# A change to a kernel

A Trainium2 kernel in raw Bass. Each change is traced through the code before it is run; then its result is given, and at the end why.

## The inputs

From the reference program:

~~~python
D_MODEL = 1024
BATCH = 1
SEQ = 512
DEPTH = 1
SSD_EXPAND = 2
SSD_D_INNER = SSD_EXPAND * D_MODEL
SSD_HEAD_DIM = 64
SSD_N_HEADS = SSD_D_INNER // SSD_HEAD_DIM
SSD_N_GROUPS = 4
SSD_HEADS_PER_GROUP = SSD_N_HEADS // SSD_N_GROUPS
SSD_D_STATE = 128
SSD_CONV_WIDTH = 4
SSD_CHUNK = 128
SSD_CONV_DIM = SSD_D_INNER + 2 * SSD_N_GROUPS * SSD_D_STATE
DT_MIN = 1e-3
DT_MAX = 1e-1
SC_WIDTH = D_MODEL
SC_CONV_WIDTH = 3
N_BRANCHES = 2
D_FF = 2816
FFN_CONV_WIDTH = 3
EPS = 1e-6
IN_SPLIT_SIZES = (SSD_D_INNER, SSD_CONV_DIM, SSD_N_HEADS,
                  SC_WIDTH, SC_WIDTH, SC_WIDTH, N_BRANCHES * D_MODEL)
D_IN_PROJ = sum(IN_SPLIT_SIZES)
HEAD_DIM = 64
MIX_WIDTH = D_MODEL
FOURIER_WIDTH = MIX_WIDTH // 2
ATTN_WIDTH = MIX_WIDTH - FOURIER_WIDTH
N_FOURIER_GROUPS = FOURIER_WIDTH // HEAD_DIM
N_SLOTS = ATTN_WIDTH // HEAD_DIM
DILATED_CONFIGS = ((128, 1), (512, 4), (2048, 16))
N_CFG = len(DILATED_CONFIGS)
N_ATTN_HEADS = N_SLOTS * N_CFG
NORM_EPS = 1e-6
def setup_inputs(seed=0):
    out = dict(first_inputs(seed))
    for name, value in second_inputs(seed + 1).items():
        if name != "x":
            out[name + "_2"] = value
    return out
def setup_inputs(seed=0):
    import zlib
    import numpy as np
    out = dict(_drawn_inputs(seed))
    spreads = {}
    factors = {'mix_post_g': 3.247,
     'ssd_conv_b': 8.0,
     'ssd_d': 4.335,
     'ssd_norm_g': 5.893,
     'ffn_pre_g': 2.853,
     'ffn_post_g': 3.795,
     'ffn_conv_b': 6.899,
     'norm_w_2': 6.819,
     'q_norm_w_2': 8.0,
     'k_norm_w_2': 8.0}
    for name, (base, spread) in spreads.items():
        noise = np.random.default_rng([zlib.crc32(name.encode()), seed]).standard_normal(out[name].shape)
        drawn = base * np.exp(spread * noise) if base else spread * noise
        out[name] = __import__('jax').numpy.asarray(drawn.astype(out[name].dtype))
    for name, factor in factors.items():
        out[name] = (out[name] * factor).astype(out[name].dtype)
    return out
~~~

## The kernel

This version passes the check below. Parts that the changes do not touch are left out, as marked.

~~~python
from contextlib import ExitStack
import numpy as np
import concourse.bass as bass
from concourse import mybir
ALU = mybir.AluOpType
ACT = mybir.ActivationFunctionType
AX = mybir.AxisListType
F32 = mybir.dt.float32
F32R = mybir.dt.float32r
P = 128
S = 512
NT = S // P
D = 1024
DB = D // P
KT = 8
UW = KT * P
EPS = 1e-6
SSD_HEADS, HEADS_G, GROUPS, HP, NSTATE = 32, 8, 4, 64, 128
FF_PAIRS = 2816 // P
CFG = 3
MASKED = -1e33
# ... lines 22 to 24 left out
U_MIX = U_NEXT + (GROUPS - 1) * N_GRP
N_MIX = 4 + 3 * DB
U_WO = U_MIX + N_MIX
U_UP = U_WO + DB
U_DOWN = U_UP + 2 * FF_PAIRS
U_ATT = U_DOWN + FF_PAIRS
N_ATT = 12
U_OUT = U_ATT + 4 * N_ATT
U_LAST = U_OUT + DB
UNITS = U_LAST + 1
R_UP = 1
R_ATT = R_UP + 2 * FF_PAIRS
E_GRP = 1
E_MIX = E_GRP + GROUPS * 6
E_UP = E_MIX + 3 * DB
E_ATT = E_UP + 2 * FF_PAIRS
E_OUT = E_ATT + 4 * N_ATT
UNIT_BANKS = (0, 1, 3)
# ... lines 43 to 49 stand in the diff
           ("ssd_g", 16), ("sc_w", DB * 3), ("ffn_w", 2 * FF_PAIRS * 4), ("qk_w", 24), ("dt_bias", 1),
           ("a_log", SSD_HEADS)]
COL = {}
_at = 0
for _n, _w in _widths:
# ... lines 55 to 57 left out
def build(nc, arrays):
    with ExitStack() as ctx:
        KB = 1024
        names = set()
        def at(name, offset, shape, dt=F32):
            assert name not in names
            names.add(name)
            n = 4
            for s in shape[1:]:
                n *= s
            assert BASE + offset + n <= 229344, (name, offset, n)
            return nc.alloc_sbuf_tensor_at(name, shape, dt, offset=BASE + offset)
        def area(offset, end):
# ... lines 71 to 93 left out
        w_hi = keep("w_hi", [P, 2, UW], F32R)
        w_lo = keep("w_lo", [P, 2, UW], F32R)
        H_AT = keep.end()
        h_hi = keep("h_hi", [P, DB, S], F32R)
        h_lo = keep("h_lo", [P, DB, S], F32R)
        FREE = keep.end()
# ... lines 100 to 122 left out
        ada_acc = at("ada_acc", FREE + 124 * KB, [P, D])
        g = area(FREE + 128 * KB + 128, FREE + 136 * KB + 256)
# ... lines 125 to 131 left out
        g = area(FREE + 32 * KB, FREE + 112 * KB)
# ... lines 133 to 136 left out
        hf = at("hf", FREE + 4 * KB, [P, 2, S])
        junk = at("junk", FREE, [P, D])
        g = area(FREE + 32 * KB, END)
        mix_hi = g("mix_hi", [P, DB, S], F32R)
        mix_lo = g("mix_lo", [P, DB, S], F32R)
        sc_hi = g("sc_hi", [P, DB, S], F32R)
        sc_lo = g("sc_lo", [P, DB, S], F32R)
        gts = g("gts", [P, 2, 3, S])
        mixf = g("mixf", [P, 2, S])
# ... lines 146 to 153 stand in the diff
        g = area(FREE + 16 * KB, GG_AT)
        fcv = g("fcv", [P, 4, S])
        af = g("af", [P, 2, S])
        act_hi = g("act_hi", [P, FF_PAIRS, S], F32R)
        act_lo = g("act_lo", [P, FF_PAIRS, S], F32R)
        g = area(FREE, END)
        yo_hi = g("yo_hi", [P, DB, S], F32R)
        yo_lo = g("yo_lo", [P, DB, S], F32R)
        dft = g("dft", [P, 2, NT, S // 2])
# ... lines 163 to 173 stand in the diff
        qsq_hi = g("qsq_hi", [P, S], F32R)
        qsq_lo = g("qsq_lo", [P, S], F32R)
        head_r = g("head_r", [P, P], F32R)
        qrt = g("qrt", [P, 3, S])
# ... lines 178 to 187 left out
        x_res = at("x_res", H_AT, [P, NT, D])
        ps = ctx.enter_context(nc.psum_tensor("ps", [P, 8, S], F32))
        acs_dram = nc.dram_tensor("acs_dram", (SSD_HEADS, S), F32, kind="Internal").ap()
        x2_dram = nc.dram_tensor("x2_dram", (P, NT, D), F32, kind="Internal").ap()
        raw_landed = [sem(f"raw_landed{i}") for i in range(4)]
        split_hi = sem("split_hi")
        split_done = sem("split_done")
        units_done = sem("units_done")
        half_done = sem("half_done")
        evacuated = sem("evacuated")
# ... lines 198 to 244 left out
        mix_steps = sem("mix_steps")
# ... lines 246 to 251 left out
        n1, n2 = norm_sems(1), norm_sems(2)
# ... lines 253 to 255 left out
        ffn_taps = sem("ffn_taps")
# ... lines 257 to 259 left out
        x2_stored = sem("x2_stored")
        att_in = sem("att_in")
# ... lines 262 to 297 left out
        start_at_one = [group_root, chunk_steps, state_steps, mod_ready, gate_steps, biased,
                        pt_ready, decays, sc_steps, y_done, mix_steps, attended, ada_steps, units_done,
# ... lines 300 to 310 left out
            return t.rearrange("p (h c) -> p h c", h=HEADS_G)
        def permuted(t):
            return t.rearrange("p (r i) -> p i r", r=NT)
        def natural(t):
# ... lines 315 to 326 stand in the diff
            return isinstance(p, int) and p == 0
        block = ctx.enter_context(nc.Block())
        @block.sync
        def _(sp):
# ... lines 331 to 333 left out
            sp.dma_start(tab[:], arrays["table"]).then_inc(tab_in, 16)
            sp.dma_start(x_tok[:], arrays["x"]).then_inc(x_in, 16)
            for k in range(8):
                sp.dma_start(ada0[:, k], arrays["ada"][k]).then_inc(ada0_in[k], 16)
            for k in range(8):
                sp.wait_ge(ada0_steps, k + 1)
                sp.dma_start(ada0[:, k], arrays["ada"][8 + k]).then_inc(ada0_in[k], 16)
            for u in range(4):
                sp.dma_start(raw[:, u], arrays["stream"][u]).then_inc(raw_landed[u], 16)
            def stream(u, slot):
                sp.wait_ge(split_done, u - 3)
                src = arrays["stream"][bass.ds(u, 1)].rearrange("u p w -> (u p) w")
                sp.dma_start(raw[:, slot], src).then_inc(raw_landed[slot], 16)
            def load_ada(a, n):
                sp.wait_ge(ada_steps, 1 + 16 * a + max(n - 2, 0))
                src = arrays["ada"][bass.ds(16 + 8 * a + n // 2, 1)].rearrange("m p w -> (m p) w")
# ... lines 350 to 365 left out
            done = U_WO
# ... lines 367 to 369 left out
                    stream(done + 4 * i + s, (done + s) % 4)
            for u in range(done + 4 * loops, UNITS):
                stream(u, u % 4)
        @block.gpsimd
# ... lines 374 to 380 stand in the diff
                                            ALU.mult).then_inc(split_hi, 1)
                for hv in range(2):
                    w = slice(hv * S, (hv + 1) * S)
                    pool.wait_ge(split_hi, 2 * u + hv + 1)
# ... lines 385 to 408 stand in the diff
            def unit(u, slot, bank, free=None, x_hi=h_hi, x_lo=h_lo, k0=0, tiles=KT, at_k=0, start=True,
                     stop=True, last=True, signal=None, each=None):
                if at_k == 0:
                    pe.wait_ge(split_done, u + 1)
                if free is not None:
                    pe.wait_ge(*free)
                for k in range(tiles):
                    if each is not None:
                        pe.wait_ge(each[0], each[1] + each[2] * k)
                    w = slice((at_k + k) * P, (at_k + k + 1) * P)
                    nc.tensor.matmul(ps[:, bank], w_hi[:, slot, w], x_hi[:, k0 + k],
                                     start=start and k == 0, stop=False)
                    nc.tensor.matmul(ps[:, bank], w_hi[:, slot, w], x_lo[:, k0 + k], start=False, stop=False)
                    mm = nc.tensor.matmul(ps[:, bank], w_lo[:, slot, w], x_hi[:, k0 + k],
                                          start=False, stop=stop and k == tiles - 1)
                if signal is not None:
                    mm.then_inc(signal, 1)
                elif last:
                    mm.then_inc(units_done, 1)
            def tiles(u, slot, bank, x_hi, x_lo, at_, of, ready=False, free=None, start=False, signal=None):
                if ready:
                    pe.wait_ge(split_done, u + 1)
# ... lines 431 to 493 left out
            def group(g, first):
                def u_(s):
                    return U_GRP + s if first else U_NEXT + N_GRP * (g - 1) + s
                def conv(j):
                    bank = UNIT_BANKS[(j + 2) % 3 if first else j % 3]
# ... lines 499 to 522 left out
                def turn(c):
# ... lines 524 to 527 left out
                    cols = slice(c * P, (c + 1) * P)
# ... lines 529 to 540 left out
                def outputs(c):
# ... lines 542 to 545 left out
                    for h in range(HEADS_G):
                        rows, hc = slice(64 * (h % 2), 64 * (h % 2) + 64), slice(h * HP, (h + 1) * HP)
# ... lines 548 to 601 left out
            for i, part in enumerate(MIX_PARTS):
# ... lines 603 to 609 left out
                if i in (16, 25):
# ... lines 611 to 614 left out
                    for hv in range(2):
                        mm = nc.tensor.matmul(ps[:, 4 + hv], ones[:], dgc[:, m, hv * S:(hv + 1) * S], start=True,
# ... lines 617 to 623 left out
                    continue
                if part == (0, 2):
                    pe.wait_ge(sc_lo_ready, 2)
                sc = part[1] == 2
# ... lines 628 to 727 stand in the diff
                        mm = nc.tensor.matmul(out, dhd[:, m], wfb[:, b], start=True, stop=True)
                mm.then_inc(wf_sums, 1)
            def half(p, x):
                j = x // 2
                u = U_ATT + N_ATT * p + j
                if x % 2 == 0:
                    tiles(u, (U_ATT + j) % 2, (R_ATT + j) % 2, h_hi, h_lo, range(0, 4), range(0, 4),
                          ready=True, free=(evacuated, E_ATT + N_ATT * p + j - 1), start=True)
                    return
                tiles(u, (U_ATT + j) % 2, (R_ATT + j) % 2, h_hi, h_lo, range(4, 8), range(4, 8), signal=units_done)
                follow(p, j)
            def follow(p, j):
                if 1 <= j <= 6:
                    m = j - 1
                    pe.wait_ge(qsq_split, 6 * p + m + 1)
                    if m == 0:
                        pe.wait_ge(head_ready, 1)
                    if m:
                        pe.wait_ge(qk_root, 6 * p + m)
                    elif not is_first(p):
                        pe.wait_ge(yf_steps, 4 * p - 2)
                    nc.tensor.matmul(ps[:, 7], head_r[:], qsq_hi[:], start=True, stop=False)
                    nc.tensor.matmul(ps[:, 7], head_r[:], qsq_lo[:], start=False, stop=True).then_inc(qk_total, 1)
                if 7 <= j <= 9:
                    c = j - 7
                    pe.wait_ge(evacuated, E_ATT + N_ATT * p + 6 + c + 1)
                    if c:
                        pe.wait_ge(v_ready, 3 * p + c)
                    else:
                        pe.wait_ge(qk_root, 6 * p + 6)
                    for t in range(NT):
                        mm = nc.tensor.transpose(ps[:, 7, t * P:(t + 1) * P], vT[:, t * P:(t + 1) * P], ident)
                    mm.then_inc(v_turned, 1)
                if j >= 10:
                    m = j - 10
                    if m:
                        pe.wait_ge(fv_ready, 2 * p + 1)
                    else:
                        pe.wait_ge(v_ready, 3 * p + 3)
                        pe.wait_ge(wf_ready, 2)
                        pe.wait_ge(evacuated, E_ATT + N_ATT * p + 10)
                    for t in range(2 * m, 2 * m + 2):
                        mm = nc.tensor.matmul(ps[:, 7, (t % 2) * 256:(t % 2) * 256 + 256], ufT[:, t * P:(t + 1) * P],
                                              blocks(wf, p), start=True, stop=True)
                    mm.then_inc(fv_done, 1)
# ... lines 773 to 780 left out
            def scores(a, r):
# ... lines 782 to 786 left out
                for out_bank, at_, cfg, keys in ((0, 0, 0, slice(0, S)), (1, 0, 1, q), (1, P, 2, q)):
                    for h in range(2):
                        rows = slice(64 * h, 64 * h + 64)
                        width = S if cfg == 0 else P
                        mm = nc.tensor.matmul(ps[:, 2 + 2 * h + out_bank, at_:at_ + width], qk[rows, cfg, q],
                                              qk[rows, CFG + cfg, keys], start=True, stop=True)
# ... lines 793 to 804 left out
            def attend(a, r):
# ... lines 806 to 809 left out
                for m in range(6):
                    cfg, tile = (0, m) if m < 4 else (m - 3, r)
                    for h in range(2):
                        rows = slice(64 * h, 64 * h + 64)
                        mm = nc.tensor.matmul(ps[rows, 6, r * P:(r + 1) * P], vN[:, cfg, tile, rows],
# ... lines 815 to 824 stand in the diff
                for r in range(NT):
                    scores(a, r)
                    half(a + 1, 6 * r)
                    half(a + 1, 6 * r + 1)
# ... lines 829 to 837 left out
            def out_turn(n):
                pe.wait_ge(evacuated, E_OUT + n + 1)
# ... lines 840 to 847 left out
            def out_tiles(n, last):
                u, bank = U_OUT + n, (R_ATT + n) % 2
# ... lines 850 to 881 left out
            slot = U_LAST % 2
            for hv in range(2):
                w = slice(hv * S, (hv + 1) * S)
                for t in range(NT):
                    bank = 4 * hv + t
# ... lines 887 to 894 left out
        def _(act):
# ... lines 896 to 916 left out
            A(dtr[:, 0], ps[0:SSD_HEADS, 0], ACT.Identity,
              bias=tab[0:SSD_HEADS, COL["dt_bias"]:COL["dt_bias"] + 1]).then_inc(evacuated, 1)
            def group(g, first):
# ... lines 920 to 929 left out
                def bias_in(j):
# ... lines 931 to 933 left out
                    bank = ps[:, UNIT_BANKS[(j + 2) % 3 if first else j % 3]]
# ... lines 935 to 952 left out
                def decay(c):
# ... lines 954 to 956 left out
                    for h in range(HEADS_G):
                        A(dec[:, c % 3, h], abc[:, c % 3, h], ACT.Relu,
                          bias=acsN[:, c, bass.ds(HEADS_G * g + h, 1)], scale=-1.0)
# ... lines 960 to 1050 left out
            for i, part in enumerate(MIX_PARTS):
# ... lines 1052 to 1055 left out
                act.wait_ge(units_done, 1 + U_MIX + i + 1)
                if m == 0 and j >= 2:
                    act.wait_ge(mix_steps, 1 + 4 * (j - 2) + 3)
                A(gts[:, j % 2, m], ps[:, UNIT_BANKS[n_use % 3]],
                  ACT.Sigmoid if m < 2 else ACT.Copy).then_inc(evacuated, 1)
# ... lines 1061 to 1069 left out
                if i in (17, 26):
                    h = (17, 26).index(i)
                    act.wait_ge(gg_spread, h + 1)
                    A(halves(gg[:, h]), ps[:, 4:6], ACT.Copy).then_inc(gg_ready, 1)
            mix_his(DB - 1)
            act.wait_ge(mix_steps, 1 + 32)
            act.dma_start(xr[:], arrays["x_classes"]).then_inc(x2_in, 16)
            act.wait_ge(coef_ready, 3)
            A(small[:, 24:25], eps[:, 0:1], ACT.Sqrt)
            def norm(n, unit_no, then, scale, shift):
                def root(m, first, r):
                    act.wait_ge(n["squared"], m + 1)
                    A(small[:, first + 4 + r:first + 5 + r], small[:, first + r:first + 1 + r],
                      ACT.Sqrt, bias=eps[:, 0:1], scale=1.0 / D).then_inc(n["root"], 1)
                def product(r, m):
                    if r < NT - 1:
                        act.wait_ge(n["product"], r + 1)
                    else:
                        act.wait_ge(units_done, 1 + unit_no + 1)
                    A(halves(br[:, r]), banks_of(r), ACT.Square, accum_out=small[:, 8 + r:9 + r]).then_inc(n["squared"], 1)
                    root(m, 8, r)
                def residual(r, m):
                    act.wait_ge(n["added"], r + 1)
                    A(br[:, r], xr[:, r], ACT.Square, accum_out=small[:, 20 + r:21 + r]).then_inc(n["squared"], 1)
                    root(m, 20, r)
                def full(r):
                    act.wait_ge(n["turned"], r + 1)
                    if r >= 2:
                        act.wait_ge(n["lo"], 2 * (r - 2) + 2)
                    for b in range(4, DB):
# ... lines 1100 to 1127 stand in the diff
            def up_round(i):
                def tap_in(j):
                    act.wait_ge(units_done, 1 + U_UP + 4 * i + j + 1)
                    if not is_first(i):
                        act.wait_ge(ffn_steps, 4 * (i - 1) + 2 * (j // 2) + 1)
                    A(fcv[:, j], ps[:, j], ACT.Identity, bias=col("ffn_w", 16 * i + 4 * j + 3),
                      scale=col("ffn_w", 16 * i + 4 * j + 2)).then_inc(evacuated, 1)
                def silu(p):
                    act.wait_ge(ffn_taps, 16 * i + 8 * p + 4)
                    A(fcv[:, 2 * p], fcv[:, 2 * p], ACT.Silu).then_inc(ffn_silu, 1)
                def hi(p):
                    act.wait_ge(ffn_steps, 4 * i + 2 * p + 1)
                    A(blocks(act_hi, 2 * i + p), af[:, p], ACT.Copy).then_inc(act_hi_ready, 1)
# ... lines 1141 to 1144 left out
                hi(0)
                tap_in(3)
                silu(1)
                hi(1)
            up_round(0)
            with act.Fori(1, FF_PAIRS // 2) as i:
# ... lines 1151 to 1161 stand in the diff
                for m in range(2):
                    A(wf[:, 2 * m:2 * m + 2], ps[:, 2 + m].rearrange("p (b w) -> p b w", b=2),
# ... lines 1164 to 1170 stand in the diff
                        act.wait_ge(qk_total, 6 * p + j)
                    if j == 0 and not first:
                        act.wait_ge(qk_moved, p)
                    A(qk_next[:, j], bank, ACT.Copy)
                    A(qsq[:], bank, ACT.Square)
                    A(qsq_hi[:], bank, ACT.Square).then_inc(evacuated, 1)
                elif j < 9:
                    if not (first and j == 6):
                        act.wait_ge(v_turned, 3 * p + j - 6)
                    A(vT[:], bank, ACT.Copy).then_inc(evacuated, 1)
                elif j == 9:
                    if not first:
                        act.wait_ge(fv_done, 2 * p)
                    A(ufT[:], bank, ACT.Copy).then_inc(evacuated, 1)
                elif j == 10:
                    if not first:
                        act.wait_ge(yf_steps, 4 * p - 1)
                    A(sgf[:], bank, ACT.Silu).then_inc(evacuated, 1)
                else:
                    if not first:
                        act.wait_ge(gate_moved, p)
                    A(sga_next[:], bank, ACT.Silu).then_inc(evacuated, 1)
# ... lines 1193 to 1199 left out
                if 7 <= j <= 9:
# ... lines 1201 to 1204 left out
                    A(vN_next[:, c], ps[:, 7].rearrange("p (t w) -> p t w", t=NT), ACT.Copy).then_inc(v_ready, 1)
                if j >= 10:
# ... lines 1207 to 1210 left out
                    A(fv[:, 2 * m:2 * m + 2], ps[:, 7].rearrange("p (t w) -> p t w", t=2),
                      ACT.Copy).then_inc(fv_ready, 1)
            def move_v(p):
                act.wait_ge(v_ready, 3 * p + 3)
                if not is_first(p):
                    act.wait_ge(attended, 1 + 4 * p)
                A(vN[:], vN_next[:], ACT.Copy).then_inc(v_moved, 1)
            def exp(a, r, h):
                act.wait_ge(biased, 1 + 8 * a + 2 * r + h + 1)
                A(pr[:, h], pr[:, h], ACT.Exp, bias=stat[:, h, 0:1], scale=-1.0,
                  accum_out=stat[:, h, 1:2]).then_inc(exped, 1)
            def pt_out(a, r, h):
                act.wait_ge(p_turned, 1 + 8 * a + 2 * r + h + 1)
                act.wait_ge(attended, 1 + 4 * a + r)
                A(pt[:, h], ps[:, 4:6].rearrange("p b w -> p (b w)")[:, 0:6 * P], ACT.Copy).then_inc(pt_ready, 1)
            def scale_bias(r):
                A(bias[:, r], bias[:, r], ACT.Copy, scale=0.25).then_inc(bias_scaled, 1)
            def take_odd(a):
                act.wait_ge(ft_done, a + 1)
                A(todd[:], ps[:, 7, S // 2:S], ACT.Copy).then_inc(odd_ready, 1)
            def hi_fourier(a):
                act.wait_ge(yf_steps, 4 * a + 3)
                A(blocks(yo_hi, a), yf[:], ACT.Copy).then_inc(yf_hi_ready, 1)
# ... lines 1234 to 1244 stand in the diff
            act.wait_ge(att_in, 16 * 2)
            with act.Fori(0, 3) as a:
                for r in range(NT):
                    exp(a, r, 0)
# ... lines 1249 to 1261 left out
            act.wait_ge(units_done, 1 + U_OUT)
            for hv in range(2):
                cols = slice(hv * S, (hv + 1) * S)
                act.dma_start(x_res[:, :, cols], x2_dram[:, :, cols]).then_inc(x_res_in[hv], 16)
            def take_out(n):
                act.wait_ge(units_done, 1 + U_OUT + n + 1)
                if n >= 2:
                    act.wait_ge(out_turned, n - 1)
                A((ufT, sgf)[n % 2][:], ps[:, (R_ATT + n) % 2], ACT.Copy).then_inc(evacuated, 1)
# ... lines 1271 to 1287 left out
            for hv in range(2):
                for t in range(NT):
                    cols = slice(hv * S, (hv + 1) * S)
                    act.wait_ge(out_steps, 4 * hv + t + 1)
                    act.dma_start(out[:, t, cols], x_res[:, t, cols]).then_inc(out_stored, 16)
            act.wait_ge(out_stored, 16 * 8)
        @block.vector
        def _(dve):
            V = nc.vector
            TT, STT, TS = V.tensor_tensor, V.scalar_tensor_tensor, V.tensor_scalar
# ... lines 1298 to 1360 left out
            def ada_piece(a, n):
                k, hv = n // 2, n % 2
# ... lines 1363 to 1402 left out
            def group(g, first):
# ... lines 1404 to 1406 left out
                def taps(j):
                    dve.wait_ge(conv_biased, 6 * g + j + 1)
                    bank = UNIT_BANKS[(j + 2) % 3 if first else j % 3]
# ... lines 1410 to 1556 left out
            last = GROUPS - 1
# ... lines 1558 to 1568 left out
            def mix(j):
                at_ = 4 * j
# ... lines 1571 to 1575 left out
                TT(mixf[:, j % 2], gts[:, j % 2, 0], gts[:, j % 2, 2], ALU.add).then_inc(mix_steps, 1)
                dve.wait_ge(mix_hi_ready, j + 1)
                TT(permuted(mix_lo[:, j]), natural(mixf[:, j % 2]), permuted(mix_hi[:, j]).bitcast(F32),
                   ALU.subtract).then_inc(mix_steps, 1)
# ... lines 1580 to 1598 left out
            TT(coef[:, 3], mod[:, 40:48], col("f_post", 0, DB), ALU.mult).then_inc(coef_ready, 1)
# ... lines 1600 to 1603 left out
            def norm(n, m, scale, shift):
# ... lines 1605 to 1609 left out
                def residual(r, k):
                    inverse(k, 16, r)
                    STT(halves(br[:, r]), banks_of(r), small[:, 16 + r:17 + r], halves(gg[:, m]), ALU.mult,
                        ALU.mult).then_inc(n["scaled"], 1)
                    dve.wait_ge(n["scaled"], r + 1)
                    TT(xr[:, r], xr[:, r], br[:, r], ALU.add).then_inc(n["added"], 1)
                def rows(r, k):
                    inverse(k, 28, r)
                    TS(br[:, r], xr[:, r], small[:, 28 + r:29 + r], None, ALU.mult).then_inc(n["rows"], 1)
                def full(r):
                    dve.wait_ge(n["turned"], r + 1)
                    if r >= 2:
                        dve.wait_ge(n["lo"], 2 * (r - 2) + 2)
                    for b in range(4):
# ... lines 1624 to 1651 stand in the diff
            def up_round(i):
                for p in range(2):
                    for j in (2 * p, 2 * p + 1):
                        dve.wait_ge(evacuated, E_UP + 4 * i + j + 1)
                        for k, late in ((1, 1), (0, 2)):
                            if k == 0:
                                dve.wait_ge(ffn_taps, 16 * i + 4 * j + 2)
                            w = col("ffn_w", 16 * i + 4 * j + k)
                            same, before = slice(late * P, S), slice(0, S - late * P)
                            STT(fcv[:, j, same], ps[:, j, before], w, fcv[:, j, same], ALU.mult,
                                ALU.add).then_inc(ffn_taps, 1)
                            carried = fcv[:, j, 0:late * P].rearrange("p (r i) -> p r i", r=late)[:, :, 1:P]
                            past = ps[:, j, S - late * P:S].rearrange("p (r i) -> p r i", r=late)[:, :, 0:P - 1]
                            STT(carried, past, w, carried, ALU.mult, ALU.add).then_inc(ffn_taps, 1)
                    dve.wait_ge(ffn_taps, 16 * i + 8 * p + 8)
                    dve.wait_ge(ffn_silu, 2 * i + p + 1)
                    TT(af[:, p], fcv[:, 2 * p], fcv[:, 2 * p + 1], ALU.mult).then_inc(ffn_steps, 1)
                    dve.wait_ge(act_hi_ready, 2 * i + p + 1)
                    TT(blocks(act_lo, 2 * i + p), af[:, p], blocks(act_hi, 2 * i + p).bitcast(F32),
                       ALU.subtract).then_inc(ffn_steps, 1)
            up_round(0)
            with dve.Fori(1, FF_PAIRS // 2) as i:
# ... lines 1674 to 1681 left out
            def split_squares(p, j):
                dve.wait_ge(evacuated, E_ATT + N_ATT * p + j + 1)
                if not (is_first(p) and j == 0):
                    dve.wait_ge(qk_total, 6 * p + j)
                TT(qsq_lo[:], qsq[:], qsq_hi[:].bitcast(F32), ALU.subtract).then_inc(qsq_split, 1)
# ... lines 1687 to 1691 left out
            def move_gate(p):
                dve.wait_ge(evacuated, E_ATT + N_ATT * p + 12)
                V.tensor_copy(sga[:], sga_next[:]).then_inc(gate_moved, 1)
            def split_y(source, gate, y, steps, hi_ready, pair, at_block):
                TT(y[:], source, gate, ALU.mult).then_inc(steps, 1)
                dve.wait_ge(hi_ready, pair + 1)
                TT(blocks(yo_lo, at_block), y[:], blocks(yo_hi, at_block).bitcast(F32),
                   ALU.subtract).then_inc(steps, 1)
# ... lines 1700 to 1780 left out
            for m in range(8):
                hv, t = m // 4, m % 4
# ... lines 1783 to 1785 left out
def lay_out(i):
# ... lines 1787 to 1797 left out
    units = []
# ... lines 1799 to 1863 left out
    dft = np.stack([np.cos(early), np.sin(early)]).reshape(2, NT, P, S // 2).transpose(2, 0, 1, 3)
# ... lines 1865 to 1868 left out
    dist = np.full((P, NT, 6 * P), MASKED)
# ... lines 1870 to 1890 left out
def kernel(**inputs):
    import concourse.bacc as bacc
    from concourse.bass_utils import run_bass_kernel_spmd
    arrays = {k: np.ascontiguousarray(v) for k, v in lay_out(inputs).items()}
# ... lines 1895 to 1900 left out
~~~

## The check

Each version is built for the chip and then run in the instruction-level simulator with its race detector on. The run must end, and the outputs must be finite and agree with the reference within bounds. A version can fail by a data race, a semaphore race, a deadlock, NaN or inf, wrong values, a read of memory that it has not written, or a refusal by the build. The simulator fills memory that was never written with NaN and refuses most reads of bytes that still belong to an earlier tile.

## Change 1, to the kernel above

~~~diff
--- before.py
+++ after.py
@@ -43,7 +43,7 @@
 LAST_Y = "y"
 MIX_PARTS = ([(0, 0), (0, 1), (1, 0), (1, 1), (0, 2), (1, 2)] + [LAST_Y] * 4 +
              [(j, m) for j in range(2, DB) for m in range(3)])
-OUTER = 5
+OUTER, AHEAD = 5, 4
 OUT_TILES = (0, 1, 2, 4, 5, 6, 3)
 _widths = [("ident", P), ("causal", P), ("head_ones", P), ("c", DB), ("ada_b", 48), ("g_pre", DB),
            ("g_post", DB), ("f_pre", DB), ("f_post", DB), ("nw2", DB), ("conv", 24 * 5), ("d_skip", 16),
@@ -146,8 +146,11 @@
         xr = at("xr", FREE, [P, NT, D])
         br = at("br", FREE + 16 * KB, [P, NT, D])
         hn = at("hn", FREE + 96 * KB, [P, 2, D])
-        wx_hi = at("wx_hi", FREE + 72 * KB, [P, OUTER - 2, UW], F32R)
-        wx_lo = at("wx_lo", FREE + (72 + 4 * (OUTER - 2)) * KB, [P, OUTER - 2, UW], F32R)
+        def wide(stage, offsets):
+            return [(at(f"{stage}{o}_hi", FREE + o * KB, [P, UW], F32R),
+                     at(f"{stage}{o}_lo", FREE + (o + 4) * KB, [P, UW], F32R)) for o in offsets]
+        wide_o = wide("wo", (64, 72, 80, 88, 104, 112, 120))
+        wide_d = wide("wd", (116, 72, 80, 88, 32, 40, 48))
         dgc = at("dgc", FREE + 116 * KB, [P, 2, D])
         GG_AT = FREE + 128 * KB + 128
         gg = at("gg", GG_AT, [P, 2, D])
@@ -163,11 +166,11 @@
         bias = g("bias", [P, NT, 6 * P])
         wf = g("wf", [P, 4, 2 * P])
         qk = g("qk", [P, 2 * CFG, S])
-        wfb = at("wfb", g.end(), [P, 4, P])
-        dhd = at("dhd", g.end() + 2 * KB, [P, 2, P])
         vN = g("vN", [P, CFG, NT, P])
         sga = g("sga", [P, S])
         qk_next = g("qk_next", [P, 2 * CFG, S])
+        wfb = at("wfb", g.end(), [P, 4, P])
+        dhd = at("dhd", g.end() + 2 * KB, [P, 2, P])
         vN_next = g("vN_next", [P, CFG, NT, P])
         sga_next = g("sga_next", [P, S])
         qsq = g("qsq", [P, S])
@@ -315,12 +318,23 @@
             return t.rearrange("p (i r) -> p i r", r=NT)
         def halves(t):
             return t.rearrange("p (h s) -> p h s", h=2)
-        def weights(slot):
-            if slot < 2:
-                return w_hi[:, slot], w_lo[:, slot]
-            return wx_hi[:, slot - 2], wx_lo[:, slot - 2]
-        def outer_slots(u):
-            return [2 + m for m in range(OUTER - 2)] + [(u + m) % 2 for m in (OUTER - 2, OUTER - 1)]
+        pair_slots = [(w_hi[:, i], w_lo[:, i]) for i in range(2)]
+        home = {U_WO + 1: (wide_o[5], U_WO - 1), U_WO + 2: (pair_slots[0], U_WO),
+                U_WO + 3: (wide_o[0], U_WO), U_WO + 4: (wide_o[1], U_WO), U_WO + 5: (wide_o[2], U_WO),
+                U_WO + 6: (wide_o[3], U_WO), U_WO + 7: (pair_slots[1], U_WO + 1),
+                U_UP: (wide_o[5], U_WO + 2), U_UP + 1: (wide_o[4], U_WO + 2), U_UP + 2: (wide_o[6], U_WO + 2),
+                U_UP + 3: (pair_slots[0], U_WO + 3), U_UP + 4: (pair_slots[1], U_UP),
+                U_DOWN + 14: (wide_d[0], U_DOWN + 12), U_DOWN + 15: (wide_d[1], U_DOWN + 12),
+                U_DOWN + 16: (wide_d[2], U_DOWN + 12), U_DOWN + 17: (wide_d[3], U_DOWN + 12),
+                U_DOWN + 18: (pair_slots[1], U_DOWN + 13), U_DOWN + 19: (pair_slots[0], U_DOWN + 14),
+                U_DOWN + 20: (wide_d[0], U_DOWN + 15), U_DOWN + 21: (wide_d[2], U_DOWN + 17),
+                U_ATT: (wide_d[4], U_DOWN + 12), U_ATT + 1: (wide_d[5], U_DOWN + 12),
+                U_ATT + 2: (wide_d[6], U_DOWN + 14), U_ATT + 3: (wide_d[1], U_DOWN + 16),
+                U_ATT + 4: (pair_slots[1], U_ATT), U_ATT + 5: (pair_slots[0], U_ATT)}
+        def home_of(u):
+            return home.get(u, (pair_slots[u % 2], u - 1))
+        def att_bank(p, j):
+            return (R_ATT + j) % 2 + (2 if is_first(p) and j in (2, 3) else 0)
         def banks_of(r):
             return ps[:, 2 * r:2 * r + 2]
         def is_first(p):
@@ -374,7 +388,7 @@
         def _(pool):
             def split(u, raw_slot, slot, landed):
                 pool.wait_ge(raw_landed[raw_slot], landed)
-                hi, lo = weights(slot)
+                hi, lo = slot
                 for hv in range(2):
                     w = slice(hv * S, (hv + 1) * S)
                     nc.gpsimd.tensor_scalar(hi[:, w], raw[:, raw_slot, w], 1.0, 1.0, ALU.mult,
@@ -385,24 +399,21 @@
                     ins = nc.gpsimd.tensor_tensor(lo[:, w], raw[:, raw_slot, w], hi[:, w].bitcast(F32),
                                                   ALU.subtract)
                 ins.then_inc(split_done, 1)
-            def slot_and_users(u):
-                for end, dead in ((U_UP, U_WO), (U_ATT, U_DOWN + 12)):
-                    m = u - (end - OUTER)
-                    if 0 <= m < OUTER - 2:
-                        return 2 + m, dead
-                    if OUTER - 2 <= m < OUTER:
-                        before = [v for v in range(end - OUTER - 2, end - OUTER) if v % 2 == u % 2][0]
-                        return u % 2, before + 1
-                return u % 2, u - 1
             pool.wait_ge(setup, 1)
-            split(0, 0, 0, 16)
-            split(1, 1, 1, 16)
+            split(0, 0, pair_slots[0], 16)
+            split(1, 1, pair_slots[1], 16)
             pool.wait_ge(row_stats, 4)
             pool.wait_ge(h_lo_ready, DB)
             nc.gpsimd.memset(ssd_acc[:], 0.0).then_inc(acc_cleared, 1)
             for u in range(2, UNITS):
-                slot, users = slot_and_users(u)
-                pool.wait_ge(units_done, 1 + users)
+                slot, dead = home_of(u)
+                pool.wait_ge(units_done, 1 + dead)
+                if u == U_UP + 1:
+                    pool.wait_ge(mix_steps, 1 + 4 * DB)
+                if u == U_UP + 4:
+                    pool.wait_ge(n1["lo"], DB)
+                if u == U_ATT + 4:
+                    pool.wait_ge(n2["lo"], DB)
                 split(u, u % 4, slot, 16 * (u // 4 + 1))
         @block.tensor
         def _(pe):
@@ -628,100 +639,96 @@
                 unit(u, u % 2, UNIT_BANKS[len(frees) % 3], frees[-3], sc_hi if sc else h_hi, sc_lo if sc else h_lo)
                 n_mix += 1
                 frees.append((evacuated, E_MIX + n_mix))
-            def by_class(u, slot, x_hi, x_lo, opens=None):
+            def by_class(u, x_hi, x_lo, opens=None):
                 pe.wait_ge(split_done, u + 1)
                 for r in (opens or range(NT)):
                     if opens and opens[r]:
                         pe.wait_ge(*opens[r])
-                    mm = one_class(r, slot, x_hi, x_lo, opens is not None, False)
+                    mm = one_class(r, u, x_hi, x_lo, opens is not None, False)
                 mm.then_inc(units_done, 1)
-            def one_class(r, slot, x_hi, x_lo, first, last):
+            def one_class(r, u, x_hi, x_lo, first, last):
                 q = slice(r * P, (r + 1) * P)
-                hi, lo = weights(slot)
+                hi, lo = home_of(u)[0]
                 for hv in range(2):
                     out, w = ps[:, 2 * r + hv], slice(hv * S, (hv + 1) * S)
                     nc.tensor.matmul(out, x_hi[:, q], hi[:, w], start=first, stop=False)
                     nc.tensor.matmul(out, x_hi[:, q], lo[:, w], start=False, stop=False)
                     mm = nc.tensor.matmul(out, x_lo[:, q], hi[:, w], start=False, stop=last)
                 return mm
-            def class_pass(r, u, operands, n, ms):
-                slots = outer_slots(u)
-                for m in ms:
-                    if r == 0:
-                        pe.wait_ge(split_done, u + m + 1)
-                    mm = one_class(r, slots[m], *operands[m], False, m == OUTER - 1)
-                    if r == NT - 1:
-                        mm.then_inc(units_done, 1)
-                    elif m == OUTER - 1:
-                        mm.then_inc(n["product"], 1)
             def turn_rows(n, r):
                 pe.wait_ge(n["rows"], r + 1)
                 for b in range(DB):
                     mm = nc.tensor.transpose(ps[:, 2 * r + b // 4, b % 4 * P:(b % 4 + 1) * P],
                                              br[:, r, b * P:(b + 1) * P], ident)
                 mm.then_inc(n["turned"], 1)
-            def two_classes(u, bank, pair, n):
-                if pair == 0:
+            def two_classes(u, bank, pair, n, ks=range(KT)):
+                if pair == 0 and ks[0] == 0:
                     pe.wait_ge(split_done, u + 1)
-                cols, slot = slice(2 * pair * P, 2 * (pair + 1) * P), u % 2
-                for k in range(KT):
+                cols = slice(2 * pair * P, 2 * (pair + 1) * P)
+                hi, lo = home_of(u)[0]
+                for k in ks:
                     if k % 4 == 0:
-                        pe.wait_ge(n["lo"], 4 * pair + 3 + k // 4)
+                        pe.wait_ge(n["lo"], ((3, 4), (6, 8))[pair][k // 4])
                     w = slice(k * P, (k + 1) * P)
-                    nc.tensor.matmul(ps[:, bank, cols], w_hi[:, slot, w], h_hi[:, k, cols],
+                    nc.tensor.matmul(ps[:, bank, cols], hi[:, w], h_hi[:, k, cols],
                                      start=(pair == 0 and k == 0), stop=False, skip_group_check=True)
-                    nc.tensor.matmul(ps[:, bank, cols], w_hi[:, slot, w], h_lo[:, k, cols], start=False, stop=False,
+                    nc.tensor.matmul(ps[:, bank, cols], hi[:, w], h_lo[:, k, cols], start=False, stop=False,
                                      skip_group_check=True)
-                    mm = nc.tensor.matmul(ps[:, bank, cols], w_lo[:, slot, w], h_hi[:, k, cols], start=False,
+                    mm = nc.tensor.matmul(ps[:, bank, cols], lo[:, w], h_hi[:, k, cols], start=False,
                                           stop=(k == KT - 1), skip_group_check=True)
-                if pair:
+                if pair and ks[-1] == KT - 1:
                     mm.then_inc(units_done, 1)
-            def across_norm(n, u, operands, units, banks):
-                every = range(OUTER)
-                class_pass(0, u, operands, n, every)
-                class_pass(1, u, operands, n, every)
-                class_pass(2, u, operands, n, every)
+            def across_norm(n, u, operands, units, banks, then):
+                def step(m, r):
+                    if r == 0:
+                        pe.wait_ge(split_done, u + m + 1)
+                    mm = one_class(r, u + m, *operands[m], False, m == OUTER - 1)
+                    if r == NT - 1:
+                        mm.then_inc(units_done, 1)
+                    elif m == OUTER - 1:
+                        mm.then_inc(n["product"], 1)
+                for m, r in ((0, 0), (1, 0), (2, 0), (3, 0), (0, 1), (1, 1), (4, 0), (2, 1), (3, 1), (4, 1)):
+                    step(m, r)
+                for m in range(4):
+                    step(m, 2)
                 turn_rows(n, 0)
-                class_pass(3, u, operands, n, range(3))
+                step(4, 2)
+                step(0, 3)
                 turn_rows(n, 1)
-                class_pass(3, u, operands, n, range(3, OUTER))
+                for m in range(1, OUTER):
+                    step(m, 3)
+                two_classes(units, banks[0], 0, n)
+                two_classes(units + 1, banks[1], 0, n)
                 turn_rows(n, 2)
-                two_classes(units[0], banks[0], 0, n)
-                two_classes(units[1], banks[1], 0, n)
+                two_classes(units + 2, banks[2], 0, n, range(4))
                 turn_rows(n, 3)
-                two_classes(units[0], banks[0], 1, n)
-                two_classes(units[1], banks[1], 1, n)
+                two_classes(units + 2, banks[2], 0, n, range(4, KT))
+                two_classes(units + 3, banks[3], 0, n)
+                for m in range(AHEAD):
+                    two_classes(units + m, banks[m], 1, n)
+                    then(m)
             for k in range(DB - OUTER):
                 pe.wait_ge(mix_steps, 1 + 4 * (k + 1))
                 if k == 0:
                     pe.wait_ge(gg_ready, 2)
-                if k == 0:
-                    by_class(U_WO, U_WO % 2, mix_hi[:, 0], mix_lo[:, 0],
-                             {3: None, 2: None, 1: (evacuated, E_UP), 0: None})
-                else:
-                    by_class(U_WO + k, (U_WO + k) % 2, mix_hi[:, k], mix_lo[:, k])
+                by_class(U_WO + k, mix_hi[:, k], mix_lo[:, k],
+                         {3: None, 2: None, 1: (evacuated, E_UP), 0: None} if k == 0 else None)
             pe.wait_ge(mix_steps, 1 + 4 * DB)
             across_norm(n1, U_WO + DB - OUTER, [(mix_hi[:, k], mix_lo[:, k]) for k in range(DB - OUTER, DB)],
-                        (U_UP, U_UP + 1), (0, 1))
-            for j in (2, 3):
-                unit(U_UP + j, (U_UP + j) % 2, j)
+                        U_UP, (0, 1, 2, 3), lambda m: None)
             with pe.Fori(1, FF_PAIRS // 2) as i:
                 for j in range(4):
                     unit(U_UP + 4 * i + j, (U_UP + j) % 2, j, (ffn_taps, 16 * (i - 1) + 4 * j + 4))
             pe.wait_ge(n1["lo"], DB)
             for k in range(FF_PAIRS - OUTER):
                 pe.wait_ge(ffn_steps, 2 * k + 2)
-                if k == 0:
-                    by_class(U_DOWN, U_DOWN % 2, act_hi[:, 0], act_lo[:, 0],
-                             {2: None, 3: None, 0: (ffn_taps, 8 * FF_PAIRS - 8), 1: (ffn_taps, 8 * FF_PAIRS)})
-                else:
-                    by_class(U_DOWN + k, (U_DOWN + k) % 2, act_hi[:, k], act_lo[:, k])
+                by_class(U_DOWN + k, act_hi[:, k], act_lo[:, k],
+                         {2: None, 3: None, 0: (ffn_taps, 8 * FF_PAIRS - 8), 1: (ffn_taps, 8 * FF_PAIRS)}
+                         if k == 0 else None)
             pe.wait_ge(ffn_steps, 2 * FF_PAIRS)
-            across_norm(n2, U_DOWN + FF_PAIRS - OUTER,
-                        [(act_hi[:, k], act_lo[:, k]) for k in range(FF_PAIRS - OUTER, FF_PAIRS)],
-                        (U_ATT, U_ATT + 1), (R_ATT % 2, (R_ATT + 1) % 2))
             def head_transforms():
                 pe.wait_ge(wf_in, 16 * 2)
+                pe.wait_ge(evacuated, E_ATT + 4)
                 for b in range(4):
                     for m in range(2):
                         out = ps[:, 2 + b // 2, (b % 2) * 256 + m * P:(b % 2) * 256 + (m + 1) * P]
@@ -815,10 +822,12 @@
                                               pt[:, h, m * P:(m + 1) * P], start=(r == 0 and m == 0),
                                               stop=(m == 5), skip_group_check=True)
                 mm.then_inc(attended, 1)
-            follow(0, 1)
-            for x in range(4, 2 * N_ATT):
+            across_norm(n2, U_DOWN + FF_PAIRS - OUTER,
+                        [(act_hi[:, k], act_lo[:, k]) for k in range(FF_PAIRS - OUTER, FF_PAIRS)],
+                        U_ATT, [att_bank(0, j) for j in range(AHEAD)], lambda j: follow(0, j))
+            for x in range(8, 2 * N_ATT):
                 half(0, x)
-                if x == 7:
+                if x == 9:
                     head_transforms()
             pe.wait_ge(att_in, 16 * 2)
             with pe.Fori(0, 3) as a:
@@ -1100,28 +1109,31 @@
                         ins = A(hn[:, r % 2, b * P:(b + 1) * P], ps[:, 2 * r + 1, (b - 4) * P:(b - 3) * P],
                                 ACT.Identity, scale=scale(b), **shift(b))
                     ins.then_inc(n["full_act"], 1)
-                def hi(r):
-                    for hv in range(2):
-                        act.wait_ge(n["full_act" if hv else "full_dve"], r + 1)
-                        A(h_hi[:, 4 * hv:4 * hv + 4, r * P:(r + 1) * P],
-                          hn[:, r % 2, hv * S:(hv + 1) * S].rearrange("p (b i) -> p b i", b=4),
-                          ACT.Copy).then_inc(n["hi"], 1)
+                def hi(r, hv):
+                    act.wait_ge(n["full_act" if hv else "full_dve"], r + 1)
+                    A(h_hi[:, 4 * hv:4 * hv + 4, r * P:(r + 1) * P],
+                      hn[:, r % 2, hv * S:(hv + 1) * S].rearrange("p (b i) -> p b i", b=4),
+                      ACT.Copy).then_inc(n["hi"], 1)
                 product(0, 0)
-                residual(0, 1)
-                product(1, 2)
+                product(1, 1)
+                residual(0, 2)
                 residual(1, 3)
+                full(0)
+                hi(0, 0)
+                hi(0, 1)
                 product(2, 4)
-                full(0)
-                hi(0)
-                residual(2, 5)
                 full(1)
-                hi(1)
-                product(3, 6)
+                hi(1, 0)
+                hi(1, 1)
+                product(3, 5)
+                residual(2, 6)
+                residual(3, 7)
                 full(2)
-                hi(2)
-                residual(3, 7)
                 full(3)
-                hi(3)
+                hi(2, 0)
+                hi(3, 0)
+                hi(2, 1)
+                hi(3, 1)
                 then()
             norm(n1, U_WO + DB - 1, lambda: None, lambda b: coef[:, 2, b:b + 1],
                  lambda b: {"bias": mod[:, 24 + b:25 + b]})
@@ -1151,11 +1163,10 @@
                 up_round(i)
             A(small[:, 31:32], eps[:, 0:1], ACT.Sqrt)
             def loads():
+                act.dma_start(x2_dram, xr[:]).then_inc(x2_stored, 16)
+                act.wait_ge(n2["lo"], DB)
                 act.dma_start(wfb[:], arrays["w_fourier"]).then_inc(wf_in, 16)
                 act.dma_start(dhd[:], arrays["dft_head"]).then_inc(wf_in, 16)
-                act.dma_start(x2_dram, xr[:]).then_inc(x2_stored, 16)
-                act.dma_start(dft[:], arrays["dft"]).then_inc(att_in, 16)
-                act.dma_start(bias[:], arrays["dist"]).then_inc(att_in, 16)
             norm(n2, U_DOWN + FF_PAIRS - 1, loads, lambda b: col("nw2", b), lambda b: {})
             def take_head_transforms():
                 act.wait_ge(wf_sums, 1)
@@ -1164,7 +1175,7 @@
                       ACT.Copy).then_inc(wf_ready, 1)
             def take(p, j):
                 act.wait_ge(units_done, 1 + U_ATT + N_ATT * p + j + 1)
-                bank = ps[:, (R_ATT + j) % 2]
+                bank = ps[:, att_bank(p, j)]
                 first = is_first(p)
                 if j < 6:
                     if not (first and j == 0):
@@ -1234,11 +1245,13 @@
             def hi_attention(a):
                 act.wait_ge(ya_steps, 1 + 2 * a + 1)
                 A(blocks(yo_hi, 4 + a), ya[:], ACT.Copy).then_inc(ya_hi_ready, 1)
-            act.wait_ge(n2["lo"], DB)
             A(head_r[:], head_ones, ACT.Copy).then_inc(head_ready, 1)
             for j in range(N_ATT):
                 take(0, j)
                 if j == 4:
+                    act.dma_start(dft[:], arrays["dft"]).then_inc(att_in, 16)
+                    act.dma_start(bias[:], arrays["dist"]).then_inc(att_in, 16)
+                if j == 5:
                     take_head_transforms()
             act.wait_ge(x2_stored, 16)
             move_v(0)
@@ -1624,28 +1637,31 @@
                         ins = TS(hn[:, r % 2, b * P:(b + 1) * P], ps[:, 2 * r, b * P:(b + 1) * P], scale(b), shift(b),
                                  ALU.mult, *((ALU.add,) if shift(b) is not None else ()))
                     ins.then_inc(n["full_dve"], 1)
-                def lo(r):
-                    for hv in range(2):
-                        dve.wait_ge(n["hi"], 2 * r + hv + 1)
-                        at_ = (slice(None), slice(4 * hv, 4 * hv + 4), slice(r * P, (r + 1) * P))
-                        TT(h_lo[at_], hn[:, r % 2, hv * S:(hv + 1) * S].rearrange("p (b i) -> p b i", b=4),
-                           h_hi[at_].bitcast(F32), ALU.subtract).then_inc(n["lo"], 1)
+                def lo(r, hv, hi_no):
+                    dve.wait_ge(n["hi"], hi_no)
+                    at_ = (slice(None), slice(4 * hv, 4 * hv + 4), slice(r * P, (r + 1) * P))
+                    TT(h_lo[at_], hn[:, r % 2, hv * S:(hv + 1) * S].rearrange("p (b i) -> p b i", b=4),
+                       h_hi[at_].bitcast(F32), ALU.subtract).then_inc(n["lo"], 1)
                 residual(0, 0)
-                rows(0, 1)
-                residual(1, 2)
+                residual(1, 1)
+                rows(0, 2)
                 rows(1, 3)
+                full(0)
+                lo(0, 0, 1)
+                lo(0, 1, 2)
+                full(1)
+                lo(1, 0, 3)
+                lo(1, 1, 4)
                 residual(2, 4)
-                full(0)
-                lo(0)
-                rows(2, 5)
-                full(1)
-                lo(1)
-                residual(3, 6)
+                residual(3, 5)
+                rows(2, 6)
+                rows(3, 7)
                 full(2)
-                lo(2)
-                rows(3, 7)
                 full(3)
-                lo(3)
+                lo(2, 0, 5)
+                lo(3, 0, 6)
+                lo(2, 1, 7)
+                lo(3, 1, 8)
             dve.wait_ge(x2_in, 16)
             dve.wait_ge(gg_ready, 2)
             norm(n1, 0, lambda b: coef[:, 2, b:b + 1], lambda b: mod[:, 24 + b:25 + b])
~~~

### Trace

1. Hunks in order.
- `AHEAD = 4`.
- `wx_hi`/`wx_lo` become 8 KiB hi/lo pairs: `wide_o` at FREE+64, 72, 80, 88, 104, 112, 120 KiB and `wide_d` at FREE+116, 72, 80, 88, 32, 40, 48 KiB.
- `wfb`/`dhd` move to just after `qk_next`.
- `home` gives each unit a slot and a `dead` count; `att_bank` adds banks 2 and 3.
- Pool's `split` uses `home_of`, with three extra waits.
- PE: `across_norm` is reordered and carries four units ahead; `head_transforms` waits on `evacuated`.
- ACT: `hi(r, hv)` is split up, `loads` waits on `n2["lo"]`, and the `dft`/`bias` DMAs come after `take(0, 4)`.
- DVE: `lo` is reordered.

2. Does the norm order deadlock? PE raises `product` to 1 and 2 at steps (4,0) and (4,1). ACT runs products 0,1 and residuals 0,1 as root numbers 1..4. DVE takes residual 0 (root 1), residual 1 (root 2), rows 0 (3), rows 1 (4). `turn_rows(n, 0)` needs only rows 1. Step (4,2) follows it and feeds `product(2, 4)`. `product(3, 5)` needs all units through class 3, which PE issues before its first `lo` wait. Residuals 2,3 are roots 7,8, and rows 2,3 wait for those. There is no cycle.

3. Counts of `hi` and `lo`: both run (0,0),(0,1),(1,0),(1,1),(2,0),(3,0),(2,1),(3,1), numbered 1..8. Pair 0 waits for 3 then 4, pair 1 for 6 then 8. These cover h blocks 0..3, then 4..7, for both classes. Reuse of `hn` at r=2 waits for lo 2, and at r=3 for lo 4. Closed.

4. PSUM banks. For n1 the ahead units use banks 0..3. In n2, `R_ATT` = 1+44 = 45, so the banks are 1, 0, 3, 2. Bank 3 holds class 1 rows read by ACT `full(1)`. Unit +2 waits only for lo 3 at k=0, but PE has already passed lo 4 in unit +0, and lo 4 follows `full_act` 2. Bank 2 closes through lo 3. `head_transforms` writes banks 2 and 3 after `pe.wait_ge(evacuated, E_ATT + 4)`, so takes 2 and 3 are finished.

5. Slots, with `dead` meaning units 0..dead-1 done. The start of `U_WO` is left out; slot 0 for `U_WO + 2` with dead `U_WO` fits an odd `U_WO`. Then `U_WO-1` was in slot 0, `U_WO` in slot 1, and `U_WO+7` takes slot 1 after `U_WO`. `U_UP+4` odd goes to slot 1, agreeing with `(U_UP + j) % 2`. `U_DOWN+18` and `+19` reuse slots of +12 and +13. `U_DOWN+20` reuses that of +14, and `+21` that of +16. All agree with their counts.

6. Wide areas over mix buffers: sc_hi/sc_lo are 64..96, dead after all mix units. gts/mixf are 96..112, and the `U_UP+1` slot at 104..112 waits for `mix_steps` 33. dgc is 116..124, read at part 25, before `U_WO-2` ends. Other tenants of 112..128 lie partly in left-out lines.

7. Wide areas over FFN buffers: act_hi is 28..72, act_lo 72..116, 2 KiB per block. Slots 72..96 cover act_lo 0..11, dead at `U_DOWN+12`. Slots 32..48 cover act_hi 2..9, and 48..56 covers 10..13 with dead +14. Live operands 17..21 are at 62..72 and 106..116. br (16..32) and hn (96..104) miss them. Closed.

8. The same areas over attention buffers, in KiB, allocated in order: yo_hi 0..16, yo_lo ..32, dft ..40, bias ..52, wf ..56, qk ..68, vN ..74, sga ..76, qk_next 76..88, then wfb 88..90 and dhd 90..91. `U_ATT`, +1 and +2 lie at 32..56. The dft and bias DMAs come after `take(0, 4)`, so units 0..4 are done, and wf is written later still. Those close. `U_ATT + 3: (wide_d[1], U_DOWN + 16)` lies at 72..80: hi 72..76 and lo 76..80. Its lo half is exactly qk_next[:, 0] and [:, 1].

9. When is qk_next written? `take(0, 0)` waits for `units_done` of `U_ATT` only, then executes `A(qk_next[:, j], bank, ACT.Copy)`. PE signals `U_ATT` at m=0 of the last loop, while unit +3's pair 1 is m=3. Between them, `then(2)` is `follow(0, 2)`, waiting for `qsq_split` 2 and `qk_root` 1. `qsq_split` 2 needs `take(0, 1)` evacuated. So both 2 KiB pieces of the lo weights are always overwritten before PE executes `lo[:, w]` for classes 2 and 3 of unit +3. Those reads get q/k activations in place of small weight remainders.

10. Is the overwrite ordered? The two ACT copies are: pair 0 of unit +3 precedes the `units_done` increment, and pair 1 follows `qsq_split` 2. They alone give wrong values. The normalisation of q/k is the other access to these bytes. Its lines are left out, but the printed parts constrain it. `qrt` has three rows for six roots, each root has its own `qk_root` count, and qk_next is released as a whole by `qk_moved`. This fits a per-j rescale of qk_next after `qk_root` j+1.

11. For j=1, `qk_root` 2 depends on `qk_total` 2, issued by `follow(0, 2)` immediately before PE starts unit +3's pair 1. A DVE rescale of qk_next[:, 1] (78..80) would then run beside PE reads of lo tiles 4..7 (k=4..7) in the same bytes. No PE wait in `two_classes` covers it, since `n["lo"]` is already 8. Engines run independently unless a semaphore joins them, as the Trainium skill's architecture overview says.

12. Remaining: wfb and dhd load after `n2["lo"]`, when `U_DOWN+17` is done. vN_next is written only after the V transposes, after `head_transforms` in PE order. `take_head_transforms` follows take 5 while PE issues the sums after unit 4. No deadlock there.

13. Forecast: the placement of `U_ATT+3` under qk_next is a fault on every schedule. By printed accesses alone it gives wrong lo weights. With the inferred in-place rescale, the race detector meets unordered DVE writes and PE reads on the same bytes before any comparison of outputs. A data race ranks first, wrong values close behind.

Verdict before the run: it fails with a data race (chance of passing: 7 in 100).

### Result

The version read memory that it had not written, or went out of bounds.

~~~text
RuntimeError: Attempt to read data for sbuf tensor wd72_lo_121 (id: 78) accessed memory that's potentially conflicting with
  - qk_next_146 (line 69, 
~~~

## Trying a fix

Steps 8 and 9 found it: `wd72_lo`, id 78, is the lo half of `U_ATT + 3` and shares bytes with `qk_next`, from the line-69 allocator. The message is cut after that. A repair needs a home untouched until all of that unit's reads end.

~~~diff
--- before.py
+++ after.py
@@ -151,5 +151,5 @@
                      at(f"{stage}{o}_lo", FREE + (o + 4) * KB, [P, UW], F32R)) for o in offsets]
         wide_o = wide("wo", (64, 72, 80, 88, 104, 112, 120))
-        wide_d = wide("wd", (116, 72, 80, 88, 32, 40, 48))
+        wide_d = wide("wd", (116, 72, 80, 88, 32, 40, 48, 56))
         dgc = at("dgc", FREE + 116 * KB, [P, 2, D])
         GG_AT = FREE + 128 * KB + 128
@@ -330,5 +330,5 @@
                 U_DOWN + 20: (wide_d[0], U_DOWN + 15), U_DOWN + 21: (wide_d[2], U_DOWN + 17),
                 U_ATT: (wide_d[4], U_DOWN + 12), U_ATT + 1: (wide_d[5], U_DOWN + 12),
-                U_ATT + 2: (wide_d[6], U_DOWN + 14), U_ATT + 3: (wide_d[1], U_DOWN + 16),
+                U_ATT + 2: (wide_d[6], U_DOWN + 14), U_ATT + 3: (wide_d[7], U_DOWN + 18),
                 U_ATT + 4: (pair_slots[1], U_ATT), U_ATT + 5: (pair_slots[0], U_ATT)}
         def home_of(u):
~~~

The pair at 56..64 covers `act_hi` blocks 14 to 17, free once `U_DOWN + 17` is done; PE finishes that unit before any wait on an attention unit, so Pool's later wait closes no cycle. The next tenant is `qk`, likely written only after six roots, behind take 5. The risks are that left-out move and a second fault hidden by the stopped run, since the change is large; both look smaller than the cure. Chance of passing: 80 in 100.

The patched version passed the check.

The run confirms that with `U_ATT + 3` at 56..64 no stale read, race or wrong value remains in the simulator; the patched version was not run on a chip. This cures the fault: the weights keep their bytes until PE has read them. It keeps all four units ahead. It orders one split later: Pool now waits for `U_DOWN + 17`, where its order behind `U_DOWN + 21` already required `U_DOWN + 16`. That `qk` is written only behind take 5 rests on left-out lines.

## Why change 1 failed

The rule that decides the case is the check's own: it refuses most reads of bytes that still belong to another tensor, and here it refused a matmul's read of its weights. `units_done` for `U_ATT` does not free the slot of `U_ATT + 3`: it covers pair 0 of that unit, but pair 1 has still to read the slot. Before the change, weights loaded ahead of attention sat in `w_hi` and `w_lo`, below `FREE`, which no printed attention buffer overlaps. By the code's semaphore order, a chip would also multiply q/k values as weights (not run).

The trace in hindsight. Steps 8 and 9 found the real overlap and its order. Step 13 chose the wrong class. Steps 10 and 11 built a DVE rescale of `qk_next` from left-out lines ("This fits a per-j rescale"), and step 13 ranked that race first, with wrong values behind it.

The printed accesses were enough. The ACT copies are ordered before PE's pair 1 by `qsq_split`, so they need no race to do harm. The first read of lost bytes is at k=0, before the k=4..7 reads that step 11 feared. Step 10's "They alone give wrong values" missed that the checker stops at that read, before any output exists.

The supposed race, if it exists, is absent from the patched version, since `U_ATT + 3` no longer lies under `qk_next`.

To carry over. When prefetched weights are placed over a buffer of the next stage, compare the last read of each weight slot with the first write of the buffer above it. The read must be ordered before that write. If a semaphore chain puts that write before the read, expect a stale-tile refusal rather than a race; if nothing orders the two, a race is possible.
